# A change to a kernel

A Trainium2 kernel in raw Bass. Each change is traced through the code before it is run; then its result is given, and at the end why.

## The inputs

From the reference program:

~~~python
D_MODEL = 1024
BATCH = 1
SEQ = 1024
DEPTH = 1
CHUNK = 64
EPS = 1e-6
A_HEADS = 8
A_HEAD_DIM = 64
A_WIDTH = A_HEADS * A_HEAD_DIM
A_PAST_CHUNKS = 8
A_BAND = A_PAST_CHUNKS + 1
A_MAX_REL = 128
B_HEADS = 4
B_HEAD_DIM = 128
B_WIDTH = B_HEADS * B_HEAD_DIM
CONV_K = 4
FFN_HIDDEN = ((8 * D_MODEL + 3 * 256 - 1) // (3 * 256)) * 256
N_MOD = 6
IN_SIZES = (A_WIDTH, A_WIDTH, A_WIDTH, 3 * B_WIDTH, B_WIDTH, B_HEADS, B_HEADS, D_MODEL, D_MODEL)
IN_DIM = sum(IN_SIZES)
IN_SPLITS = tuple(int(s) for s in np.cumsum(IN_SIZES)[:-1])
kernel_name = "hybrid_chunk_attn_gated_deltanet_adaln"
_drawn_inputs = setup_inputs
def setup_inputs(seed: int = 0) -> dict:
    key = jax.random.key(seed)
    ks = jax.random.split(key, 18)
    f32 = jnp.float32
    def nrm(k, shape, scale):
        return jax.random.normal(k, shape, f32) * scale
    x = nrm(ks[0], (BATCH, SEQ, D_MODEL), 1.0)
    c = nrm(ks[1], (BATCH, D_MODEL), 1.0)
    w_ada = nrm(ks[2], (DEPTH, D_MODEL, N_MOD * D_MODEL), 0.5 * D_MODEL ** -0.5)
    b_ada = nrm(ks[3], (DEPTH, N_MOD * D_MODEL), 0.02)
    norm1_g = 1.0 + nrm(ks[4], (DEPTH, D_MODEL), 0.02)
    norm2_g = 1.0 + nrm(ks[5], (DEPTH, D_MODEL), 0.02)
    w_in = nrm(ks[6], (DEPTH, D_MODEL, IN_DIM), D_MODEL ** -0.5)
    rel_table = nrm(ks[7], (DEPTH, A_HEADS, 2 * A_MAX_REL + 1), 0.2)
    w_conv = nrm(ks[8], (DEPTH, CONV_K, 3 * B_WIDTH), CONV_K ** -0.5)
    a_log = jnp.log(jax.random.uniform(ks[9], (DEPTH, B_HEADS), f32, 1.0, 16.0))
    dt = jnp.exp(jax.random.uniform(ks[10], (DEPTH, B_HEADS), f32, math.log(1e-3), math.log(1e-1)))
    dt_bias = dt + jnp.log(-jnp.expm1(-dt))
    gdn_norm_g = 1.0 + nrm(ks[11], (DEPTH, B_HEAD_DIM), 0.02)
    w_branch_a = nrm(ks[12], (DEPTH, A_WIDTH, D_MODEL), A_WIDTH ** -0.5)
    w_branch_b = nrm(ks[13], (DEPTH, B_WIDTH, D_MODEL), B_WIDTH ** -0.5)
    w_out = nrm(ks[14], (DEPTH, D_MODEL, D_MODEL), D_MODEL ** -0.5)
    w_ffn_in = nrm(ks[15], (DEPTH, D_MODEL, 2 * FFN_HIDDEN), D_MODEL ** -0.5)
    w_ffn_out = nrm(ks[16], (DEPTH, FFN_HIDDEN, D_MODEL), FFN_HIDDEN ** -0.5)
    final_g = 1.0 + nrm(ks[17], (D_MODEL,), 0.02)
    return {"x": x, "c": c, "w_ada": w_ada, "b_ada": b_ada, "norm1_g": norm1_g,
            "norm2_g": norm2_g, "w_in": w_in, "rel_table": rel_table, "w_conv": w_conv,
            "a_log": a_log, "dt_bias": dt_bias, "gdn_norm_g": gdn_norm_g,
            "w_branch_a": w_branch_a, "w_branch_b": w_branch_b, "w_out": w_out,
            "w_ffn_in": w_ffn_in, "w_ffn_out": w_ffn_out, "final_g": final_g}
def setup_inputs(seed=0):
    import zlib
    import numpy as np
    out = dict(_drawn_inputs(seed))
    spreads = {}
    factors = {'b_ada': 3.085,
     'norm1_g': 8.0,
     'norm2_g': 8.0,
     'rel_table': 8.0,
     'a_log': 3.767,
     'gdn_norm_g': 8.0,
     'final_g': 2.881}
    for name, (base, spread) in spreads.items():
        noise = np.random.default_rng([zlib.crc32(name.encode()), seed]).standard_normal(out[name].shape)
        drawn = base * np.exp(spread * noise) if base else spread * noise
        out[name] = jnp.asarray(drawn.astype(out[name].dtype))
    for name, factor in factors.items():
        out[name] = (out[name] * factor).astype(out[name].dtype)
    return out
~~~

## The kernel

This version passes the check below. Parts that the changes do not touch are left out, as marked.

~~~python
from contextlib import ExitStack
import concourse.bass as bass
from concourse import mybir
F32 = mybir.dt.float32
F32R = mybir.dt.float32r
I32 = mybir.dt.int32
ALU = mybir.AluOpType
ACT = mybir.ActivationFunctionType
AX_X = mybir.AxisListType.X
P = 128
S = 1024
D = 1024
KT = D // P
NT = S // P
HALF = S // 2
EPS = 1e-6
# ... lines 17 to 36 left out
SH1, SC1, GT1, SH2, SC2, GT2 = (8 * n for n in range(6))
# ... lines 38 to 42 left out
    def __init__(self, eng, sem, base=0):
        self.eng, self.sem, self.base, self.n = eng, sem, base, 0
    def link(self, ins):
        ins.then_inc(self.sem, 1)
        self.n += 1
        self.eng.wait_ge(self.sem, self.base + self.n)
def bc(ap, n):
    return ap.unsqueeze(2).broadcast_to([ap.shape[0], ap.shape[1], n])
def bc_mid(ap, n):
    return ap.unsqueeze(1).broadcast_to([ap.shape[0], n, ap.shape[1]])
def heads(ap):
    return ap.rearrange("p (h c) -> p h c", h=B_H)
def rsqrt(ch, eng, v, y, t):
    ch.link(eng.tensor_scalar(t.bitcast(I32), v.bitcast(I32), 1, None, ALU.arith_shift_right))
    ch.link(eng.tensor_scalar(y.bitcast(I32), t.bitcast(I32), -1.0, RSQRT_MAGIC, ALU.mult, ALU.add))
    for _ in range(3):
        ch.link(eng.tensor_tensor(t, y, y, ALU.mult))
        ch.link(eng.scalar_tensor_tensor(t, t, -0.5, v, ALU.mult, ALU.mult))
        ch.link(eng.scalar_tensor_tensor(y, t, 1.5, y, ALU.add, ALU.mult))
RSQRT_LINKS = 11
def hybrid_layer(nc, x, c, w_ada, b_ada, norm1_g, norm2_g, w_in, rel_rev, w_conv, a_log, dt_bias,
                 gdn_norm_g, w_branch_a, w_branch_b, w_out, w_ffn_in, w_ffn_out, final_g, out):
    with ExitStack() as ctx:
# ... lines 66 to 71 left out
        def sem(name):
            return ctx.enter_context(nc.semaphore(name))
# ... lines 74 to 87 left out
        act_hi = sb("act_hi", [P, KT, S], F32R)
        act_lo = sb("act_lo", [P, KT, S], F32R)
        w_raw = sb("w_raw", [P, NR, KT, P])
        w_hi = sb("w_hi", [P, 2, KT, P], F32R)
        w_lo = sb("w_lo", [P, 2, KT, P], F32R)
        est = sb("est", [P, 2, S])
        tmp = sb("tmp", [P, S])
        ident = sb("ident", [P, P])
        ones = sb("ones", [P, P])
        incl = sb("incl", [P, P])
        after = sb("after", [P, P])
# ... lines 99 to 101 left out
        modT = sb("modT", [P, 48])
        gs = sb("gs", [P, KT])
        gs2 = sb("gs2", [P, KT])
        gt1h = sb("gt1h", [P, KT])
# ... lines 106 to 108 left out
        ss = sb("ss", [P, NT])
        rr = sb("rr", [P, NT])
        rt = sb("rt", [P, NT])
# ... lines 112 to 132 left out
        dg0 = tmp[:, :].rearrange("p (t q) -> p t q", t=NT)
        with ExitStack() as st1:
# ... lines 135 to 164 left out
            bias = sbin(st1, "bias", [P, 2, 2 * P])
# ... lines 166 to 174 left out
            a_raw = sbin(st1, "a_raw", [P, 2, KT, P])
# ... lines 176 to 180 left out
        with ExitStack() as st3:
            xT = sbin(st3, "xT", [P, KT, S])
# ... lines 183 to 187 left out
        with ExitStack() as st4:
            sbin(st4, "xT_kept", [P, KT, S])
            frow = sbin(st4, "frow", [P, NT, D])
            gbc = sbin(st4, "gbc", [P, D])
        with ExitStack() as pst:
            ps = [psin(pst, f"ps{n}", [P, S]) for n in range(2)]
            aS = psin(pst, "aS", [P, S])
            aT = psin(pst, "aT", [P, HALF])
            gps = psin(pst, "gps", [P, HALF])
        with ExitStack() as pst2:
            pm = [psin(pst2, f"pm{n}", [P, S]) for n in range(4)]
# ... lines 199 to 208 left out
        xn_ready, hi_ready, lo_ready = sem("xn_ready"), sem("hi_ready"), sem("lo_ready")
        raw_in = [sem(f"raw_in{n}") for n in range(NR)]
        wa_in = sem("wa_in")
        whi_ready, wlo_ready, dense_mm = sem("whi_ready"), sem("wlo_ready"), sem("dense_mm")
# ... lines 213 to 238 left out
            "at_mm", "at_read", "pv_mm", "pv_read", "ya_stored"))
        ya_free, yb_free = sem("ya_free"), sem("yb_free")
        y_in = [sem(f"y_in{n}") for n in range(4)]
        z_in = [sem("z_in0"), sem("z_in1")]
        yz_ready, yhi_ready, ylo_ready = sem("yz_ready"), sem("yhi_ready"), sem("ylo_ready")
# ... lines 244 to 249 stand in the diff
        gth_ready, gu_read, hhi_ready, hlo_ready = sem("gth_ready"), sem("gu_read"), sem("hhi_ready"), sem("hlo_ready")
        gbc_in, ft_mm, ss_read = sem("gbc_in"), sem("ft_mm"), sem("ss_read")
        row_ready, out_stored = sem("row_ready"), sem("out_stored")
        D_CONV, D_A, D_B, D_M, D_O, D_F = 5, 13, 29, 45, 53, 61
        def raw_count(ds, i=0):
# ... lines 255 to 264 left out
        Q_AT = {s: q for q, s in enumerate(GSLOT)}
# ... lines 266 to 280 left out
            return t[:, h * P:(h + 1) * P]
        def ext_skew(h):
            v = ext_d[bass.ds(h, 1), P - 1:P - 1 + P * (EXT - 1)]
            return v.rearrange("a (p n) -> (a p) n", n=EXT - 1)[:, 0:2 * P]
        def diagonal(t, d):
# ... lines 286 to 291 stand in the diff
            def load_unit(ds, i, view, col):
                if ds >= NR:
                    sp.wait_ge(wlo_ready, ds - NR + 1 + 4 * i)
                sp.dma_start(w_raw[:, ds % NR], view[:, :, bass.ds(col, P)]).then_inc(raw_in[ds % NR], 16)
            for row, v in ((V_C, c), (V_ADA, b_ada), (V_N1, norm1_g), (V_N2, norm2_g), (V_NG, gdn_norm_g)):
# ... lines 297 to 305 left out
            def load_ada(n):
                if n >= 2:
                    sp.wait_ge(mod_mm, n - 1)
                for e, col in enumerate((SH1 * P, SC1 * P)):
                    sp.dma_start(adab[:, n % 2, :, e * 256:(e + 1) * 256],
                                 w_ada_v[:, :, col + n * 256:col + (n + 1) * 256]).then_inc(ada_in[n % 2], 16)
# ... lines 312 to 331 left out
            def store_conv(d):
                sp.wait_ge(est_ready, d)
                sp.dma_start(qkvb_d[group(d) * P:(group(d) + 1) * P, :], est[:, d % 2, :])\
# ... lines 335 to 343 left out
            for d in range(2, D_A):
# ... lines 345 to 351 left out
                if d == 8:
                    sp.wait_ge(xT_stored, 16)
                    sp.wait_ge(lo_ready, KT)
# ... lines 355 to 385 left out
            def next_gst(t):
                after_step(t, Q_TV)
                load_gst(t + 1, slice(0, 8), gst_in)
# ... lines 389 to 468 left out
            def projection_b(i, last):
# ... lines 470 to 476 left out
                for e in range(2):
                    sp.dma_start(bias[:, e, :], ext_skew(i * 2 + e)).then_inc(bias_in, 16)
# ... lines 479 to 489 left out
            def load_merge_unit(ds, i):
                sp.wait_ge(wlo_ready, ds - NR + 1 + 4 * i)
# ... lines 492 to 495 left out
            def load_y(k):
                src = ya_d[k * P:(k + 1) * P, :] if k < 4 else yb_d[(k - 4) * P:(k - 3) * P, P:P + S]
                sp.dma_start(yst[:, (k + 1) % 4, :], src).then_inc(y_in[k % 4], 16)
# ... lines 499 to 528 left out
            sp.wait_ge(dense_mm, D_O)
            sp.wait_ge(pair_free, 10)
            sp.dma_start(xT[:, :, :], xT_d.rearrange("(k p) t -> p k t", p=P)).then_inc(xT_in, 16)
# ... lines 532 to 555 left out
            sp.dma_start(gbc[:, :], bass.AP(final_g.tensor, 0, [[0, P], [1, D]])).then_inc(gbc_in, 16)
# ... lines 557 to 561 left out
        def _(pool):
# ... lines 563 to 565 left out
            pool.memset(ident[:, :], 0.0).then_inc(pool_chain, 1)
            pool.memset(ones[:, :], 1.0).then_inc(pool_chain, 1)
# ... lines 568 to 593 left out
            pool.tensor_scalar(ext[:, P - 1:EXT], rrow[:, :], rrow[:, 0:1], 1.0 / SCALE,
                               ALU.subtract, ALU.mult).then_inc(ext_ready, 1)
# ... lines 596 to 599 left out
            def store(ds, i, dst):
# ... lines 601 to 604 left out
                pool.dma_start(dst, est[:, ds % 2, :]).then_inc(est_stored[ds % 2], 16)
# ... lines 606 to 628 left out
            pool.wait_ge(lo_ready, KT)
# ... lines 630 to 664 left out
            def gdn_slot(t, s):
# ... lines 666 to 676 left out
                if q == Q_TV:
# ... lines 678 to 681 left out
                    pool.tensor_tensor(Xm[:, :], Xm[:, :], vn[:, :], ALU.add).then_inc(xm_ready, 1)
# ... lines 683 to 710 left out
        def _(pe):
            for s in (adam_mm, ast_free[0], ast_free[1], gdn_mm, o_mm):
                pe.sem_inc(s, LEAD)
            def dense_k(ds, k, dst, hi, lo, first, last):
                for n, (wt, at) in enumerate(((w_hi, hi), (w_hi, lo), (w_lo, hi))):
                    for h in range(2):
                        cols = slice(h * HALF, (h + 1) * HALF)
                        ins = pe.matmul(dst[:, cols], wt[:, ds % 2, k, :], at[:, cols],
                                        start=(first and n == 0), stop=(last and n == 2))
                return ins
            def unit_k(ds, i, k, dst):
                if k == 0:
                    pe.wait_ge(wlo_ready, ds + 1 + 4 * i)
# ... lines 724 to 728 left out
                if k == KT - 1:
                    ins.then_inc(dense_mm, 1)
            def in_step(k0, k1):
                steps = [(d, k) for k in range(k0, min(k1, 6)) for d in range(2)]
                return steps + [(d, k) for d in range(2) for k in range(max(k0, 6), k1)]
            def units01(n):
                for d, k in in_step(2 * n, 2 * n + 2):
                    if d == 0:
                        pe.wait_ge(lo_ready, k + 1)
                    ins = dense_k(d, k, ps[d], act_hi[:, k, :], act_lo[:, k, :], k == 0, k == 7)
                    if k == 7:
                        ins.then_inc(dense_mm, 1)
# ... lines 741 to 743 left out
            pe.transpose(gps[:, 0:n], vrow[:, :], ident[0:n, 0:n]).then_inc(vecT_mm, 1)
# ... lines 745 to 758 left out
            pe.wait_ge(wlo_ready, 2)
            for n in range(4):
# ... lines 761 to 765 left out
                for q in range(4):
                    col = 8 * (q // 2) + 2 * n + q % 2
# ... lines 768 to 874 left out
            with pe.Fori(0, 4) as i:
                for s in range(32):
# ... lines 877 to 879 left out
                    if s % 4 == 3:
                        a = s // 4
                        pe.wait_ge(asc_ready, i * ADA_PER + a + 3)
                        pe.matmul(aS[:, bass.ds(i * ADA_PER + a, 1)], asc[:, a % 2, :], ones[:, 0:1],
                                  start=True, stop=True).then_inc(adam_mm, 1)
            def attention_slot(i, s):
                for m in range(16):
                    e, qt = divmod(m, NT)
                    nk_ = min(BAND, qt + 1)
                    rows = slice(e * A_D, (e + 1) * A_D)
# ... lines 890 to 895 left out
                    if s == SC_AT[m + 1]:
# ... lines 897 to 901 left out
                        for kt in range(nk_):
                            dst = aT[:, kt * P:(kt + 1) * P] if kt < 4 else fifth(s)
                            ins = pe.transpose(dst, Pm[:, kt * P:(kt + 1) * P], ident[:, :])
# ... lines 905 to 921 left out
                for e in range(2):
                    if s == VT_AT[e]:
# ... lines 924 to 930 left out
                        rows = slice(e * A_D, (e + 1) * A_D)
                        for kt in range(NT):
                            ins = pe.transpose(aT[:, kt * A_D:(kt + 1) * A_D], ast[rows, 2, kt * P:(kt + 1) * P],
                                               ident[rows, rows])
# ... lines 935 to 944 left out
            def merge_k(b, k):
                ins = dense_k(D_M + b, k, pm[2 * (b % 2) + k // 4], y_hi[:, k, :], y_lo[:, k, :],
                              k % 4 == 0, k % 4 == 3)
                if k == 7:
                    ins.then_inc(dense_mm, 1)
            pe.wait_ge(wlo_ready, D_M + 2)
            for b, k in in_step(0, 8):
                pe.wait_ge(ylo_ready, k + 1)
                merge_k(b, k)
            for b in range(2, 8):
                d = D_M + b
                pe.wait_ge(wlo_ready, d + 1)
# ... lines 957 to 963 stand in the diff
                    pe.wait_ge(pair_free, 9)
                if b >= 4:
                    pe.wait_ge(x2_ready, b - 3)
                for k in range(8):
                    if b == 0:
# ... lines 969 to 990 stand in the diff
                    pe.wait_ge(wlo_ready, ds + 1 + 8 * i)
                    if e == 0 and n > 1:
                        pe.wait_ge(gu_read, n + 4 * i if read is None else read)
                    for k in range(KT):
                        ins = dense_k(ds, k, pm[e + (2 if n == 1 else 0)], act_hi[:, k, :], act_lo[:, k, :],
                                      k == 0, k == 7)
                    ins.then_inc(dense_mm, 1)
            def ffn_out(p, i, bs):
                for b in bs:
# ... lines 1000 to 1003 left out
                    dst = pm[2 + b % 2]
                    for e in range(2):
                        for n, (wt, at) in enumerate(((o_hi, h_hi), (o_hi, h_lo), (o_lo, h_hi))):
                            for h in range(2):
                                cols = slice(h * HALF, (h + 1) * HALF)
                                ins = pe.matmul(dst[:, cols], wt[:, e, b * P:(b + 1) * P], at[:, p % 2, e, cols],
                                                start=(e == 0 and n == 0), stop=(e == 1 and n == 2))
                    ins.then_inc(o_mm, 1)
            def ffn_body(n, i, read=None):
                gate_up(2 * n, i, read)
# ... lines 1014 to 1025 stand in the diff
                ffn_body(2, it)
                ffn_body(3, it)
            ffn_body(10, 0)
            ffn_out(10, 0, range(8))
            token_sums(1)
            for t in range(NT):
                if t >= 4:
                    pe.wait_ge(row_ready, t - 3)
# ... lines 1034 to 1040 stand in the diff
        @block.scalar
        def _(act):
            for s in (gdn_read, exp_ready, pv_read, at_read):
                act.sem_inc(s, LEAD)
            def split_hi(ds, i=0):
                act.wait_ge(raw_in[ds % NR], raw_count(ds, i))
                if ds >= 2:
                    act.wait_ge(dense_mm, ds - 1 + 4 * i)
                act.activation(w_hi[:, ds % 2], w_raw[:, ds % NR], ACT.Copy).then_inc(whi_ready, 1)
# ... lines 1050 to 1055 left out
            for t in range(NT):
# ... lines 1057 to 1059 left out
                act.activation(tmp[:, :], xr[:, t % 4, :], ACT.Square, accum_out=ss[:, t:t + 1])\
# ... lines 1061 to 1070 left out
            split_hi(0)
            split_hi(1)
            for n in range(4):
                if n < 3:
                    ada_rows(n + 1)
                for k in (2 * n, 2 * n + 1):
                    act.wait_ge(xn_ready, k + 1)
                    act.activation(act_hi[:, k, :], est[:, k % 2, :], ACT.Identity,
                                   bias=modT[:, SH1 + k:SH1 + k + 1]).then_inc(hi_ready, 1)
# ... lines 1080 to 1089 left out
            def pre_squares(t):
# ... lines 1091 to 1094 left out
                for h in range(B_H):
                    act.activation(hd(junk, h), hd(pk[:, e, 0], h), ACT.Square, accum_out=ssq[:, 0, t, h:h + 1])\
                        .then_inc(ssk_ready, 1)
            def query_squares(t):
# ... lines 1099 to 1104 left out
                for h in range(B_H):
                    ins = act.activation(hd(junk, h), hd((gps, aT)[e], h), ACT.Square,
                                         accum_out=ssq[:, 1, t, h:h + 1])
                ins.then_inc(pre_read[e], 1)
            def evac_conv(ds, i, col, beside=lambda: None):
                act.wait_ge(dense_mm, ds + 1 + 4 * i)
# ... lines 1111 to 1116 left out
                act.activation(est[:, ds % 2, :], ps[ds % 2][:, :], ACT.Copy, scale=col).then_inc(tap_ready, 1)
                split_hi(ds + 2, i)
                beside()
                act.wait_ge(taps_ready, ds + 4 * i)
                act.activation(tmp[:, :], est[:, ds % 2, :], ACT.Tanh).then_inc(th_ready, 1)
            for d in range(D_CONV):
                if d == 0:
                    split_hi(2)
                    act.wait_ge(lo_ready, KT)
                    act.activation(est[0:8, 0, :], ps[0][0:8, :], ACT.Copy).then_inc(ab_read, 1)
# ... lines 1127 to 1134 left out
            act.activation(eg[:, :, :, :].rearrange("p a t h -> p (a t h)"), aS[:, HALF:HALF + 96], ACT.Exp)\
                .then_inc(eg_ready, 1)
            act.wait_ge(lo_ready, KT)
            act.wait_ge(xT_stored, 16)
            for d in range(D_CONV, D_A):
                def beside():
# ... lines 1141 to 1147 left out
                    else:
                        for k in range(KT):
# ... lines 1150 to 1156 left out
            def gdn_read_act(t, q, order=None):
                dst = {Q_TV: vn, Q_T0: Tm, Q_Y5: Tm, Q_Z: zt, Q_W: Tm}.get(q)
                if dst is not None:
                    act.wait_ge(gdn_mm, t * NQ + q + 1 + LEAD)
                    act.activation(dst[:, :], gps[:, :], ACT.Copy).then_inc(gdn_read, 1)
# ... lines 1162 to 1165 left out
                if q == Q_KY:
                    act.wait_ge(gdn_read, t * NQ + Q_AY + 1 + LEAD)
                    for h in range(B_H):
                        act.activation(hd(junk, h), hd(om, h), ACT.Square, accum_out=sso[:, h:h + 1])\
                            .then_inc(sso_ready, 1)
            def evac(ds, i, kind):
                act.wait_ge(dense_mm, ds + 1 + 4 * i)
                act.wait_ge(est_ready, ds - 1 + 4 * i)
                if kind == "z":
                    act.activation(tmp[:, :], ps[ds % 2][:, :], ACT.Tanh, scale=0.5).then_inc(th_ready, 1)
                else:
                    act.wait_ge(conv_stored[ds % 2], 32)
                    act.wait_ge(est_stored[ds % 2], 16 * ((ds - 1) // 2 - 2) + 32 * i)
                    if kind == "copy":
                        act.activation(est[:, ds % 2, :], ps[ds % 2][:, :], ACT.Copy).then_inc(est_ready, 1)
                    else:
                        act.activation(est[:, ds % 2, :], ps[ds % 2][:, :], ACT.Tanh, scale=0.5)\
                            .then_inc(est_ready, 1)
                split_hi(ds + 2, i)
# ... lines 1185 to 1212 left out
            def exp_act(i, s):
                for m in range(16):
                    if s == SC_AT[m]:
                        w = min(BAND, m % NT + 1) * P
                        act.wait_ge(negm_ready, i * 16 + m + 1)
                        act.activation(Pm[:, 0:w], aS[:, 0:w], ACT.Exp, scale=SCALE, bias=negm[:, m % 2:m % 2 + 1],
# ... lines 1219 to 1224 left out
                    exp_act(i, s)
                    if s % 8 == 0 and s:
                        evac(D_B + s // 8 - 1, i, "tanh")
                attention_act(i, 32)
                evac(D_B + 3, i, "tanh")
# ... lines 1230 to 1236 stand in the diff
                act.wait_ge(y_in[k % 4], 16 * (k // 4 + 1))
                if k >= 4:
                    act.wait_ge(yz_ready, k - 3)
                act.activation(y_hi[:, k, :], yst[:, (k + 1) % 4, :], ACT.Copy).then_inc(yhi_ready, 1)
            for b in range(8):
# ... lines 1242 to 1255 stand in the diff
                if ahead:
                    split_hi(ds + 2, 2 * i)
                act.wait_ge(gu_read, n + 4 * i)
                act.activation(est[:, 0, :], pm[2 if n == 1 else 0][:, :], ACT.Tanh, scale=0.5)\
                    .then_inc(gth_ready, 1)
                if ahead:
                    split_hi(ds + 3, 2 * i)
                act.wait_ge(gu_read, n + 1 + 4 * i)
                act.activation(h_hi[:, (n // 2) % 2, n % 2, :], est[:, 1, :], ACT.Copy).then_inc(hhi_ready, 1)
# ... lines 1265 to 1285 left out
        def _(dve):
# ... lines 1287 to 1289 left out
            def split_lo(ds, i=0):
                dve.wait_ge(whi_ready, ds + 1 + 4 * i)
                dve.tensor_tensor(w_lo[:, ds % 2], w_raw[:, ds % NR], w_hi[:, ds % 2].bitcast(F32), ALU.subtract)\
                    .then_inc(wlo_ready, 1)
            dve.wait_ge(act_chain, 1)
            ch.link(dve.scalar_tensor_tensor(cs[:, :], cth[:, :], 1.0, vT[:, V_C:V_C + 8], ALU.add, ALU.mult))
# ... lines 1296 to 1298 left out
            def evac_x(t):
                dve.wait_ge(xt_mm, t + 1)
                dve.tensor_copy(xT0[:, :, t * P:(t + 1) * P], ps[t % 2][:, :].rearrange("p (k q) -> p k q", k=KT))\
                    .then_inc(xt_read, 1)
            def ada_sum(n):
                dve.wait_ge(ada_in[n % 2], 32 * (n // 2 + 1))
                dst = asum[:, n % 2, :]
                ch.link(dve.tensor_scalar(dst, adab[:, n % 2, 0, :], cs[:, 0:1], None, ALU.mult))
                for k in range(1, 5):
                    ins = dve.scalar_tensor_tensor(dst, adab[:, n % 2, k, :], cs[:, k:k + 1], dst,
                                                   ALU.mult, ALU.add)
# ... lines 1310 to 1315 left out
            ch.link(dve.tensor_scalar(ss[:, :], ss[:, :], 1.0 / D, EPS, ALU.mult, ALU.add))
            rsqrt(ch, dve, ss[:, :], rr[:, :], rt[:, :])
            dve.wait_ge(consts_ready, 3)
            dve.tensor_tensor(dg0, bc_mid(ident[:, :], NT), bc(rr[:, :], P), ALU.mult).then_inc(diag_ready, 1)
            dve.wait_ge(xt_read, NT)
            ada_sum(0)
            split_lo(0)
            split_lo(1)
            def norm_scale(k, x_t, gain, rb, n0):
                if k >= 2:
                    dve.wait_ge(lo_ready, n0 + k - 1)
                dve.scalar_tensor_tensor(est[:, k % 2, :], x_t, gain, rb, ALU.mult, ALU.mult).then_inc(xn_ready, 1)
            def norm_lo(k, sh, n0):
                dve.wait_ge(hi_ready, n0 + k + 1)
                dve.scalar_tensor_tensor(act_lo[:, k, :], est[:, k % 2, :], modT[:, sh + k:sh + k + 1],
                                         act_hi[:, k, :].bitcast(F32), ALU.add, ALU.subtract).then_inc(lo_ready, 1)
            def both(v):
                return v.rearrange("p (a k) -> p a k", a=2)
            for n in range(4):
# ... lines 1335 to 1337 left out
                two = slice(2 * n, 2 * n + 2)
                dve.tensor_tensor(both(modT[:, 0:16])[:, :, two], both(gps[:, 0:16])[:, :, two],
                                  both(vT[:, V_ADA:V_ADA + 16])[:, :, two], ALU.add).then_inc(mod_ready, 1)
                dve.wait_ge(mod_ready, n + 1)
                ch.link(dve.scalar_tensor_tensor(gs[:, two], modT[:, SC1 + 2 * n:SC1 + 2 * n + 2], 1.0,
                                                 vT[:, V_N1 + 2 * n:V_N1 + 2 * n + 2], ALU.add, ALU.mult))
                if n == 0:
                    dve.wait_ge(rb_mm, 1)
                for k in (2 * n, 2 * n + 1):
                    norm_scale(k, xT0[:, k, :], gs[:, k:k + 1], aS[:, :], 0)
                for k in (2 * n, 2 * n + 1):
                    norm_lo(k, SH1, 0)
# ... lines 1350 to 1363 left out
            def conv(ds, i, taps):
# ... lines 1365 to 1373 left out
                dve.scalar_tensor_tensor(e, tmp[:, :], 1.0, e, ALU.add, ALU.mult).then_inc(est_ready, 1)
# ... lines 1375 to 1437 left out
            def gdn_dve(t, q):
# ... lines 1439 to 1451 left out
                if q == Q_U6:
                    dve.wait_ge(gdn_mm, done + LEAD)
                    dve.tensor_tensor(Uf[:, :], Um[:, :], gps[:, :], ALU.subtract).then_inc(gdn_read, 1)
                if q == Q_V:
                    dve.wait_ge(gdn_mm, done + LEAD)
                    dve.tensor_tensor(ym[:, :], zt[:, :], gps[:, :], ALU.subtract).then_inc(gdn_read, 1)
                if q == Q_AY:
                    dve.wait_ge(gdn_mm, done + LEAD)
                    dve.tensor_tensor(om[:, :], om[:, :], gps[:, :], ALU.add).then_inc(gdn_read, 1)
# ... lines 1461 to 1466 left out
            def gdn_out(t):
# ... lines 1468 to 1473 left out
                dve.tensor_tensor(heads(on[:, :]), heads(om[:, :]), bc(ro[:, :], P), ALU.mult).then_inc(on_ready, 1)
# ... lines 1475 to 1482 left out
            with dve.Fori(0, 4) as i:
                ch = Chain(dve, vec_chain, i * LINKS_A + base)
                for s in range(32):
                    if s in Q_AT:
                        gdn_dve(i, Q_AT[s])
                    if s % 8 == 0 and s:
                        split_lo(D_A + s // 8 + 1, i)
# ... lines 1490 to 1494 left out
                dve.scalar_tensor_tensor(est[:, (D_A + 3) % 2, :], tmp[:, :], 1.0, ps[(D_A + 3) % 2][:, :],
                                         ALU.add, ALU.mult).then_inc(est_ready, 1)
                split_lo(D_A + 5, i)
# ... lines 1498 to 1501 left out
            dve.tensor_tensor(modT[:, 16:48], aS[:, 0:32], vT[:, V_ADA + 16:V_ADA + 48], ALU.add).then_inc(ada_all, 1)
            dve.wait_ge(ada_all, 1)
            ch.link(dve.scalar_tensor_tensor(gs2[:, :], modT[:, SC2:SC2 + 8], 1.0, vT[:, V_N2:V_N2 + 8],
                                             ALU.add, ALU.mult))
            ch.link(dve.tensor_scalar(gt1h[:, :], modT[:, GT1:GT1 + 8], 0.5, None, ALU.mult))
            ch.link(dve.tensor_scalar(gt2h[:, :], modT[:, GT2:GT2 + 8], 0.5, None, ALU.mult))
            base += ch.n
            def scores_dve(i, m):
# ... lines 1510 to 1513 left out
                ins = dve.tensor_tensor(near, near, bias[:, e, 2 * P - min(w, 2 * P):2 * P], ALU.add)
# ... lines 1515 to 1531 left out
            with dve.Fori(0, 4) as i:
                ch = Chain(dve, vec_chain, i * LINKS_B + base)
                dve.wait_ge(bias_in, i * 32 + 32)
                ch.link(dve.memset(bias[0:A_D, :, 3 * A_D:4 * A_D], NEG))
                for s in range(32):
# ... lines 1537 to 1544 left out
                    if s % 8 == 0 and s:
                        split_lo(D_B + s // 8 + 1, i)
                gdn_out(i + 4)
                split_lo(D_B + 5, i)
# ... lines 1549 to 1555 left out
            def y_lo_part(k):
                dve.wait_ge(yhi_ready, k + 1)
                dve.tensor_tensor(y_lo[:, k, :], yst[:, (k + 1) % 4, :], y_hi[:, k, :].bitcast(F32), ALU.subtract)\
# ... lines 1559 to 1569 left out
            for b in range(8):
                split_lo(D_M + b + 2)
                e = est[:, b % 2, :]
                dve.wait_ge(gate_in, 32 * (b + 1))
                dve.wait_ge(dense_mm, D_M + b + 1)
                ch.link(dve.scalar_tensor_tensor(e, gst2[:, 0, :], 1.0, pm[2 * (b % 2)][:, :], ALU.add, ALU.mult))
                dve.scalar_tensor_tensor(tmp[:, :], gst2[:, 1, :], 1.0, pm[2 * (b % 2) + 1][:, :],
                                         ALU.add, ALU.mult).then_inc(pair_free, 1)
                dve.wait_ge(pair_free, b + 3)
                dve.tensor_tensor(e, e, tmp[:, :], ALU.add).then_inc(merged_ready, 1)
                dve.wait_ge(mhi_ready, b + 1)
                dve.tensor_tensor(act_lo[:, b, :], e, act_hi[:, b, :].bitcast(F32), ALU.subtract)\
# ... lines 1582 to 1613 stand in the diff
                if ahead:
                    split_lo(ds + 2, 2 * i)
                dve.wait_ge(gth_ready, n + 1 + 4 * i)
                ch.link(dve.scalar_tensor_tensor(est[:, 0, :], est[:, 0, :], 1.0, pm[2 if n == 1 else 0][:, :],
                                                 ALU.add, ALU.mult))
                if ahead:
                    split_lo(ds + 3, 2 * i)
                dve.wait_ge(dense_mm, ds + 2 + 8 * i)
                if n >= 2:
                    dve.wait_ge(hhi_ready, n + 4 * i)
                dve.tensor_tensor(est[:, 1, :], est[:, 0, :], pm[3 if n == 1 else 1][:, :], ALU.mult)\
# ... lines 1625 to 1627 left out
                dve.tensor_tensor(h_lo[:, (n // 2) % 2, n % 2, :], est[:, 1, :],
                                  h_hi[:, (n // 2) % 2, n % 2, :].bitcast(F32), ALU.subtract)\
                    .then_inc(hlo_ready, 1)
            def split_o(p, i):
                for e in range(2):
                    dve.wait_ge(ohi_ready, 2 * p + e + 1 + 4 * i)
                    dve.tensor_tensor(o_lo[:, e, :], f_raw[:, e, :], o_hi[:, e, :].bitcast(F32), ALU.subtract)\
                        .then_inc(olo_ready, 1)
            def accumulate(p, i, bs):
                for b in bs:
# ... lines 1638 to 1640 left out
                    dve.scalar_tensor_tensor(xT[:, b, :], pm[2 + b % 2][:, :], gt2h[:, b:b + 1], xT[:, b, :],
                                             ALU.mult, ALU.add).then_inc(po_free, 1)
# ... lines 1643 to 1661 left out
            for b in range(8):
                add_squares(1, b - 1)
                accumulate(10, 0, [b])
            token_rsqrt(1)
            dve.wait_ge(gbc_in, 16)
            for t in range(NT):
                dve.wait_ge(ft_mm, t + 1)
                dve.scalar_tensor_tensor(frow[:, t, :], pm[(t + 1) % 4][:, :], rr[:, t:t + 1], gbc[:, :],
# ... lines 1670 to 1672 left out
def kernel(**inputs):
# ... lines 1674 to 1687 left out
    args.append(nc.dram_tensor("out_0_dram", (S, D), F32, kind="ExternalOutput").ap())
    hybrid_layer(nc, *args)
    r = _run(nc, [arrays], core_ids=[0])
    return r.results[0]["out_0_dram"].reshape(1, S, D)
~~~

## The check

Each version is built for the chip and then run in the instruction-level simulator with its race detector on. The run must end, and the outputs must be finite and agree with the reference within bounds. A version can fail by a data race, a semaphore race, a deadlock, NaN or inf, wrong values, a read of memory that it has not written, or a refusal by the build. The simulator fills memory that was never written with NaN and refuses most reads of bytes that still belong to an earlier tile. The race detector takes semaphore waits and drains, with what follows from them, as order. Queue order serves between TensorE's matmuls and transposes, except in the row-tile case below; on another engine it does not order a compute instruction's write after an earlier compute instruction's read, whatever the distance. It also counts as data races, when nothing orders them, two engines on one PSUM bank and 32-partition quadrant, reads included; two matmuls from different row tiles of one tiling mode into one bank and quadrant; and two Pool instructions in which different Q7 cores both read or both write the same 16 partitions, the cores being counted from each operand's start partition. A wait on an engine's compute instruction covers its earlier compute instructions. Most reads of SBUF or PSUM bytes last written under another tensor's name are refused, padding included.

## Change 1, to the kernel above

~~~diff
--- before.py
+++ after.py
@@ -244,6 +244,7 @@
         gate_in, merged_ready, pair_free = sem("gate_in"), sem("merged_ready"), sem("pair_free")
         mhi_ready, mlo_ready = sem("mhi_ready"), sem("mlo_ready")
         xT_in, x2_ready, sq_ready, sqs_ready = sem("xT_in"), sem("x2_ready"), sem("sq_ready"), sem("sqs_ready")
+        half_mm = sem("half_mm")
         ss2_mm, diag2_ready, rb2_mm = sem("ss2_mm"), sem("diag2_ready"), sem("rb2_mm")
         o_in = [sem("o_in0"), sem("o_in1")]
         ohi_ready, olo_ready, o_mm, po_free = sem("ohi_ready"), sem("olo_ready"), sem("o_mm"), sem("po_free")
@@ -286,6 +287,8 @@
             return heads(t[d * BLK:(d + 1) * BLK, :])[:, :, d * BLK:(d + 1) * BLK]
         def diagonal_d(dram_t, t, d):
             return dram_t[bass.ds(t, 1)].rearrange("a (h d) i j -> (a d) i h j", h=B_H)[d]
+        def half(h):
+            return slice(h * HALF, (h + 1) * HALF)
         block = ctx.enter_context(nc.Block())
         @block.sync
         def _(sp):
@@ -957,7 +960,7 @@
                 pe.wait_ge(pair_free, b + 1)
                 for k in range(8):
                     merge_k(b, k)
-            for b in range(8):
+            for b in range(6):
                 d = D_O + b
                 pe.wait_ge(wlo_ready, d + 1)
                 if b == 0:
@@ -969,22 +972,50 @@
                         pe.wait_ge(mlo_ready, k + 1)
                     ins = dense_k(d, k, pm[b % 4], act_hi[:, k, :], act_lo[:, k, :], k == 0, k == 7)
                 ins.then_inc(dense_mm, 1)
+            def dense_half(ds, h, k, dst):
+                for n, (wt, at) in enumerate(((w_hi, act_hi), (w_hi, act_lo), (w_lo, act_hi))):
+                    ins = pe.matmul(dst[:, half(h)], wt[:, ds % 2, k, :], at[:, k, half(h)],
+                                    start=(k == 0 and n == 0), stop=(k == 7 and n == 2))
+                return ins
+            def half_sums(h):
+                pe.wait_ge(sqs_ready, 6 + h)
+                for n, src in enumerate((tmp[:, :], est[:, 1, :])):
+                    if n:
+                        pe.wait_ge(sq_ready, 8 + 2 * h)
+                    for t in range(4):
+                        col = h * HALF + n * 4 + t
+                        ins = pe.matmul(pm[2][:, col:col + 1], src[:, col - n * 4 - t + t * P:col - n * 4 - t + (t + 1) * P],
+                                        ones[:, 0:1], start=True, stop=True)
+                ins.then_inc(ss2_mm, 1)
+            def half_scales(h):
+                pe.wait_ge(diag2_ready, h + 1)
+                for t in range(4 * h, 4 * h + 4):
+                    ins = pe.matmul(pm[3][:, t * P:(t + 1) * P], ones[:, :], dg0[:, t, :], start=True, stop=True)
+                ins.then_inc(rb2_mm, 1)
+            for b in (6, 7):
+                pe.wait_ge(wlo_ready, D_O + b + 1)
+                pe.wait_ge(x2_ready, b - 3)
+                for k in range(8):
+                    ins = dense_half(D_O + b, 0, k, pm[b % 4])
+                ins.then_inc(half_mm, 1)
+            for b in (6, 7):
+                for k in range(8):
+                    ins = dense_half(D_O + b, 1, k, pm[b % 4])
+                    if (b, k) == (6, 3):
+                        half_sums(0)
+                    if (b, k) == (7, 1):
+                        half_scales(0)
+                ins.then_inc(dense_mm, 1)
             def token_sums(norm):
-                for n, (count, src) in enumerate(((None, tmp[:, :]), (8 * norm + 8, est[:, 1, :]))):
+                for n, (count, src) in enumerate(((None, tmp[:, :]), (10 * norm + 8, est[:, 1, :]))):
                     if count is None:
-                        pe.wait_ge(sqs_ready, 6 * norm + 6)
+                        pe.wait_ge(sqs_ready, 7 * norm + 6)
                     else:
                         pe.wait_ge(sq_ready, count)
                     for t in range(NT):
                         ins = pe.matmul(pm[0][:, n * 8 + t:n * 8 + t + 1], src[:, t * P:(t + 1) * P], ones[:, 0:1],
                                         start=True, stop=True)
                 ins.then_inc(ss2_mm, 1)
-            token_sums(0)
-            pe.wait_ge(x2_ready, 8)
-            pe.wait_ge(diag2_ready, 1)
-            for t in range(NT):
-                ins = pe.matmul(pm[3][:, t * P:(t + 1) * P], ones[:, :], dg0[:, t, :], start=True, stop=True)
-            ins.then_inc(rb2_mm, 1)
             def gate_up(n, i, read=None):
                 for e in range(2):
                     ds = D_F + 2 * n + e
@@ -1014,12 +1045,18 @@
                 ffn_out(n - 1, i, range(4))
                 gate_up(2 * n + 1, i)
                 ffn_out(n - 1, i, range(4, 8))
-            pe.wait_ge(wlo_ready, D_F + 2)
-            for e, k in in_step(0, KT):
-                pe.wait_ge(lo_ready, KT + k + 1)
-                ins = dense_k(D_F + e, k, pm[e], act_hi[:, k, :], act_lo[:, k, :], k == 0, k == 7)
-                if k == 7:
-                    ins.then_inc(dense_mm, 1)
+            for h in range(2):
+                for e in range(2):
+                    pe.wait_ge(wlo_ready, D_F + e + 1)
+                    for k in range(KT):
+                        pe.wait_ge(lo_ready, KT + 8 * h + k + 1)
+                        ins = dense_half(D_F + e, h, k, pm[e])
+                        if h == 0 and (e, k) == (0, 5):
+                            half_sums(1)
+                        if h == 0 and (e, k) == (1, 3):
+                            half_scales(1)
+                    if h:
+                        ins.then_inc(dense_mm, 1)
             gate_up(1, 0)
             ffn_body(1, 0, read=1)
             with pe.Fori(0, 4) as it:
@@ -1034,7 +1071,7 @@
                 if t == 0:
                     pe.wait_ge(po_free, 8 * 11 + 2)
                 if t == 3:
-                    pe.wait_ge(ss_read, 2)
+                    pe.wait_ge(ss_read, 3)
                 for k in range(KT):
                     ins = pe.transpose(pm[(t + 1) % 4][:, k * P:(k + 1) * P], xT[:, k, t * P:(t + 1) * P], ident[:, :])
                 ins.then_inc(ft_mm, 1)
@@ -1230,7 +1267,7 @@
             gdn_read_act(NT, Q_TO, 0)
             def squares(norm, b):
                 if b >= 3:
-                    act.wait_ge(sqs_ready, 6 * norm + b - 2)
+                    act.wait_ge(sqs_ready, 7 * norm + b - 2)
                 act.activation(tmp[:, :] if b == 0 else est[:, b % 2, :], xT[:, b, :], ACT.Square)\
                     .then_inc(sq_ready, 1)
             for k in range(8):
@@ -1242,14 +1279,31 @@
                 split_hi(D_M + b + 2)
                 act.wait_ge(merged_ready, b + 1)
                 act.activation(act_hi[:, b, :], est[:, b % 2, :], ACT.Copy).then_inc(mhi_ready, 1)
-            for b in range(8):
+            for b in range(6):
                 split_hi(D_O + b + 2)
                 act.wait_ge(x2_ready, b + 1)
                 squares(0, b)
+            def half_squares(b, h):
+                act.wait_ge(sqs_ready, b - 2)
+                act.wait_ge(x2_ready, b + 1 + 2 * h)
+                act.activation(est[:, b % 2, half(h)], xT[:, b, half(h)], ACT.Square)\
+                    .then_inc(sq_ready, 1)
+            def half_hi(h, k):
+                act.wait_ge(xn_ready, KT + 8 * h + k + 1)
+                act.activation(act_hi[:, k, half(h)], est[:, k % 2, half(h)], ACT.Identity,
+                               bias=modT[:, SH2 + k:SH2 + k + 1]).then_inc(hi_ready, 1)
+            half_squares(6, 0)
+            half_squares(7, 0)
+            split_hi(D_F)
+            half_squares(6, 1)
+            for k in range(3):
+                half_hi(0, k)
+            split_hi(D_F + 1)
+            half_squares(7, 1)
+            for k in range(3, KT):
+                half_hi(0, k)
             for k in range(KT):
-                act.wait_ge(xn_ready, KT + k + 1)
-                act.activation(act_hi[:, k, :], est[:, k % 2, :], ACT.Identity,
-                               bias=modT[:, SH2 + k:SH2 + k + 1]).then_inc(hi_ready, 1)
+                half_hi(1, k)
             def ffn_hidden(n, i, ahead=True):
                 ds = D_F + 2 * n
                 act.wait_ge(dense_mm, ds + 1 + 8 * i)
@@ -1582,32 +1636,77 @@
                     .then_inc(mlo_ready, 1)
             def add_squares(norm, b):
                 if 1 <= b <= 6:
-                    dve.wait_ge(sq_ready, 8 * norm + b + 1)
+                    dve.wait_ge(sq_ready, 10 * norm + b + 1)
                     if b > 1:
-                        dve.wait_ge(sqs_ready, 6 * norm + b - 1)
+                        dve.wait_ge(sqs_ready, 7 * norm + b - 1)
                     dve.tensor_tensor(tmp[:, :], tmp[:, :], est[:, b % 2, :], ALU.add).then_inc(sqs_ready, 1)
             def token_rsqrt(norm):
-                dve.wait_ge(ss2_mm, norm + 1)
+                dve.wait_ge(ss2_mm, 2 * norm + 1)
                 ch.link(dve.tensor_copy(rt[:, :], pm[0][:, 8:16]))
                 dve.tensor_tensor(ss[:, :], pm[0][:, 0:8], rt[:, :], ALU.add).then_inc(ss_read, 1)
-                dve.wait_ge(ss_read, norm + 1)
+                dve.wait_ge(ss_read, 2 * norm + 1)
                 ch.link(dve.tensor_scalar(ss[:, :], ss[:, :], 1.0 / D, EPS, ALU.mult, ALU.add))
                 rsqrt(ch, dve, ss[:, :], rr[:, :], rt[:, :])
             dve.wait_ge(xT_in, 16)
-            for b in range(8):
+            for b in range(6):
                 split_lo(D_O + b + 2)
                 add_squares(0, b - 1)
                 dve.wait_ge(dense_mm, D_O + b + 1)
                 dve.scalar_tensor_tensor(xT[:, b, :], pm[b % 4][:, :], gt1h[:, b:b + 1], xT[:, b, :],
                                          ALU.mult, ALU.add).then_inc(x2_ready, 1)
-            token_rsqrt(0)
-            dve.tensor_tensor(dg0, bc_mid(ident[:, :], NT), bc(rr[:, :], P), ALU.mult).then_inc(diag2_ready, 1)
-            dve.wait_ge(rb2_mm, 1)
+            add_squares(0, 5)
+            def half_x2(b, h):
+                dve.wait_ge(*((half_mm, b - 5) if h == 0 else (dense_mm, D_O + b + 1)))
+                dve.scalar_tensor_tensor(xT[:, b, half(h)], pm[b % 4][:, half(h)], gt1h[:, b:b + 1], xT[:, b, half(h)],
+                                         ALU.mult, ALU.add).then_inc(x2_ready, 1)
+            def half_add(h):
+                dve.wait_ge(sq_ready, 7 + 2 * h)
+                dve.wait_ge(sqs_ready, 5)
+                dve.tensor_tensor(tmp[:, half(h)], tmp[:, half(h)], est[:, 0, half(h)], ALU.add)\
+                    .then_inc(sqs_ready, 1)
+            def half_rsqrt(h):
+                two = slice(4 * h, 4 * h + 4)
+                sums = pm[2][:, h * HALF:h * HALF + 8]
+                dve.wait_ge(ss2_mm, h + 1)
+                ch.link(dve.tensor_copy(rt[:, two], sums[:, 4:8]))
+                dve.tensor_tensor(ss[:, two], sums[:, 0:4], rt[:, two], ALU.add).then_inc(ss_read, 1)
+                dve.wait_ge(ss_read, h + 1)
+                ch.link(dve.tensor_scalar(ss[:, two], ss[:, two], 1.0 / D, EPS, ALU.mult, ALU.add))
+                rsqrt(ch, dve, ss[:, two], rr[:, two], rt[:, two])
+                dve.tensor_tensor(dg0[:, two], bc_mid(ident[:, :], 4), bc(rr[:, two], P), ALU.mult)\
+                    .then_inc(diag2_ready, 1)
+            def half_norm(h, k):
+                j = KT + 8 * h + k
+                if k == 0:
+                    dve.wait_ge(rb2_mm, h + 1)
+                if k >= 2:
+                    dve.wait_ge(lo_ready, j - 1)
+                if k < KT:
+                    dve.scalar_tensor_tensor(est[:, k % 2, half(h)], xT[:, k, half(h)], gs2[:, k:k + 1],
+                                             pm[3][:, half(h)], ALU.mult, ALU.mult).then_inc(xn_ready, 1)
+                if k:
+                    dve.wait_ge(hi_ready, j)
+                    dve.scalar_tensor_tensor(act_lo[:, k - 1, half(h)], est[:, (k - 1) % 2, half(h)],
+                                             modT[:, SH2 + k - 1:SH2 + k], act_hi[:, k - 1, half(h)].bitcast(F32),
+                                             ALU.add, ALU.subtract).then_inc(lo_ready, 1)
+            half_x2(6, 0)
+            half_x2(7, 0)
+            half_add(0)
+            half_rsqrt(0)
+            half_x2(6, 1)
+            split_lo(D_F)
+            for k in range(3):
+                half_norm(0, k)
+            half_x2(7, 1)
+            half_add(1)
+            for k in range(3, 6):
+                half_norm(0, k)
+            split_lo(D_F + 1)
+            half_rsqrt(1)
+            for k in range(6, KT + 1):
+                half_norm(0, k)
             for k in range(KT + 1):
-                if k < KT:
-                    norm_scale(k, xT[:, k, :], gs2[:, k:k + 1], pm[3][:, :], KT)
-                if k:
-                    norm_lo(k - 1, SH2, KT)
+                half_norm(1, k)
             dve.sem_inc(po_free, 2)
             def ffn_hidden(n, i, ahead=True, between=lambda: None):
                 ds = D_F + 2 * n
~~~

### Trace

1. Hunks in order.
- New semaphore `half_mm`; helper `half(h)`, columns `h*512:(h+1)*512`, one bank of a `pm` tile.
- PE: the out-projection loop shrinks to b=0..5. Units 6 and 7 run by halves (`dense_half`) into `pm[2]`, `pm[3]`, with `half_sums` (writes `pm[2]`, reads `tmp`, `est[:,1]`) and `half_scales` (writes `pm[3]`, reads `dg0`) between. `token_sums` gets new counts; `token_sums(0)`, `pe.wait_ge(x2_ready, 8)` and the broadcast block go.
- PE: the first FFN pair runs by halves into `pm[0]`, `pm[1]`; the `ss_read` wait becomes 3.
- ACT: `squares` count; `half_squares`, `half_hi`; `split_hi(61)`, `split_hi(62)` move.
- DVE: new counts; `half_x2`, `half_add`, `half_rsqrt`, `half_norm`; `split_lo(61)`, `split_lo(62)` move.

2. Counts for norm 0. `x2_ready`: 1..6 full, 7=(6,0), 8=(7,0), 9=(6,1), 10=(7,1). `half_squares` waits `b+1+2h` = 7, 8, 9, 10: matches. `sq_ready`: 6 full, then 7, 8, 9, 10 in the same order; `half_add` waits 7, 9 and `half_sums` waits 8, 10. `sqs_ready`: b=1..5 give 5, `half_add` gives 6 and 7; `half_sums` waits `6+h`. Totals 10 and 7 fit `10*norm` and `7*norm`: `token_sums(1)` waits 13 (7+6) and 18 (10+8). `ss2_mm` and `ss_read` reach 2, then 3 in norm 1. `xn_ready`, `hi_ready`, `lo_ready` run 9..16 for h=0 and 17..24 for h=1, in k order on each engine.

3. Can two increments meet one wait? `half_mm`, `dense_mm`, `ss2_mm`, `rb2_mm` come from matmuls only; the Trainium skill, "TensorE: Matmul & The Clock Gate", states that matmuls complete in program order. `ins` in the b loop is not overwritten by `half_sums`, whose `ins` is local. `dense_mm` reaches 60, 61 at (6,1), (7,1) and 62, 63 at the FFN halves h=1, as before. Each other semaphore has one incrementing engine.

4. Deadlock walk. PE (6,0) needs `wlo_ready` 60, `x2_ready` 3; (7,0) needs 61 and 4; the b=4, 5 trips supply them. At (6,3) `half_sums(0)` needs `sqs_ready` 6, `sq_ready` 8: DVE `half_x2(6,0)`, `(7,0)`, `half_add(0)` need only `half_mm` 1, 2 and ACT's first half square. At (7,1) `half_scales(0)` needs `diag2_ready` 1 from `half_rsqrt(0)`, which needs `ss2_mm` 1. ACT `split_hi(61)` waits `dense_mm` 60, posted at the end of (6,1); DVE `half_x2(6,1)`, `split_lo(61)` follow. `half_norm(0,0..2)` needs `rb2_mm` 1; it waits `hi_ready` 9, 10, given by `half_hi(0,0..1)`; `half_hi(0,2)` needs `xn_ready` 11, given by k=2. `split_hi(62)` waits `dense_mm` 61. DVE k=3..5 reaches `lo_ready` 13, `xn_ready` 14, then `split_lo(62)`. PE e=0, k=0..5 needs `lo_ready` 9..14.

5. That last value needs care. `half_norm(0,k)` posts the low part of k-1: k=1 gives 9, k=5 gives 13. `lo_ready` 14 comes at k=6. PE at `(h,e,k)=(0,0,5)` runs `pe.wait_ge(lo_ready, KT + 8*h + k + 1)` = 14 before `dense_half`, and only after that calls `half_sums(1)`, which posts `ss2_mm` 2. DVE's order is `for k in range(3, 6): half_norm(0, k)`, `split_lo(D_F + 1)`, `half_rsqrt(1)`, `for k in range(6, KT + 1)`. `half_rsqrt(1)` begins with `dve.wait_ge(ss2_mm, h + 1)` = 2. So DVE waits for `ss2_mm` 2 before issuing `half_norm(0,6)`, the sole source of `lo_ready` 14, and PE waits for 14 before `half_sums(1)`.

6. The base of `lo_ready` is checked against the passing code. `norm_lo(k, SH1, 0)` runs eight times in norm 1, leaving 8; the removed wait `lo_ready, KT + k + 1` with `norm_lo(k-1, SH2, KT)` agrees. No other printed line increments it. Recount: `half_norm(0,0)` no increment; k=1→9, 2→10, 3→11, 4→12, 5→13. The inner wait `j - 1` at k=5 is 12, consistent. `ss2_mm`: only `half_sums(0)` before this point, value 1. The cycle holds on every schedule: PE needs 14 with 13 posted, DVE needs 2 with 1 posted.

7. Races that could be met before the cycle. `pm[2]` (6,0) overwrite: `x2_ready` 3 covers the b=2 read of both banks; `pm[3]` likewise with 4. `half_x2(6,0)` reads bank 0 of `pm[2]` while PE writes `pm[3]` bank 0 or `pm[2]` bank 1: different banks. `half_sums(0)` writes `pm[2]` columns 0..7 after `sqs_ready` 6, later on DVE than `half_x2(6,0)`. Its `start=True` clears bits of bank 0 only, per the Trainium skill, "PSUM — Partial Sum Buffer", while the open group of (6,1) sits in bank 1. The source slice reduces to `h*512 + t*128`, in range.

8. `half_rsqrt(0)` writes `dg0[:, 0:4]` = `tmp[:, 0:512]`; PE's reads of it are covered by `ss2_mm` 1. The last `rsqrt` link waits before the `dg0` product. `ss`, `rt` writes follow earlier chain waits. `half_scales(0)` writes `pm[3]` bank 0 after `diag2_ready` 1, behind `half_x2(7,0)`. `half_norm(0,*)` reads that bank while PE writes bank 1 for (7,1); `half_x2(7,1)` waits `dense_mm` 61.

9. `est` reuse. `half_squares(6,0)` writes `est[:,0,half0]` after `sqs_ready` 4, the b=4 add. `(7,0)` waits 5, the b=5 add. `half_norm(0,0)` overwrites `est[:,0,half0]`, last read by `half_add(0)`: the chain waits in `half_rsqrt(0)` cover it. `half_norm(0,1)` overwrites `est[:,1,half0]`, read by PE in `half_sums(0)`: `ss2_mm` 1. For k≥2 the wait `lo_ready j-1` covers the DVE read of k-2 and, through `hi_ready`, ACT's. `half_add(0)` and `half_add(1)` follow add b=5 by `sqs_ready` 5.

10. `act_hi[:,k,half0]` is rewritten by `half_hi(0,k)` while PE (7,1) reads half 1 only; the half-0 reads ended at `half_mm` 2, which DVE waited before `xn_ready` 9. `act_lo` is the same. Weight slot 1: `split_hi(61)` waits `dense_mm` 60, after both halves of unit 59; `split_lo` follows `whi_ready`. FFN e=0 writes `pm[0]` after `lo_ready` 9, behind the DVE reads at b=4. The loads behind `raw_in` are left out; their printed wait is `wlo_ready` at `ds-NR+1`, which earlier splits give.

11. Legality. New DVE operations take at most one PSUM tensor input each; ACT reads SBUF; matmul outputs stay inside one bank; `half` is defined before the block. One more semaphore is small growth. One-column matmuls use fp32 SBUF operands and a 4-byte PSUM output.

12. Weighing. Steps 7 to 10 find every access ahead of the cycle ordered, and step 11 gives no ground for refusal. The cycle of steps 5 and 6 is certain: PE should stop at `lo_ready` 14 in the first FFN half, DVE at `ss2_mm` 2 in `half_rsqrt(1)`, ACT at `xn_ready` 15. The run is forecast to deadlock.

Verdict before the run: it deadlocks (chance of passing: 3 in 100).

### Result

The version deadlocked.

~~~text
DeadlockException: Deadlock detected!
simulate(): machine quiescent with 64 timeline(s) still parked — deadlock:
  core 0 I-4404: parked on SemWait { wait: SyncWait { sync_type: semaphore, id: 131, ant_name: Some("lo_ready"), wait_mode: sem_ge_imm, wait_value: Some(14), wait_reg: None }, receive_overhead_ns: 29 }
  core 0 I-6939: parked on SemWait { wait: SyncWait { sync_type: semaphore, id: 129, ant_name: Some("xn_ready"), wait_mode: sem_ge_imm, wait_value: Some(15), wait_reg: None }, receive_overhead_ns: 8 }
[cut]
~~~

## Trying a fix

Steps 5 and 6 already found this fault. I-4404 is parked at `lo_ready` 14, which PE needs before its `half_sums(1)`; I-6939 is ACT at `xn_ready` 15, which `half_norm(0, 6)` must post. PE must post `ss2_mm` 2 while only `lo_ready` 13 is needed.

~~~diff
--- before.py
+++ after.py
@@ -1052,5 +1052,5 @@
                         pe.wait_ge(lo_ready, KT + 8 * h + k + 1)
                         ins = dense_half(D_F + e, h, k, pm[e])
-                        if h == 0 and (e, k) == (0, 5):
+                        if h == 0 and (e, k) == (0, 4):
                             half_sums(1)
                         if h == 0 and (e, k) == (1, 3):
~~~

At (0, 4) PE needs `lo_ready` 13, posted by `half_norm(0, 5)`, and `half_sums(1)` finds `sqs_ready` 7 and `sq_ready` 10 already due. DVE then passes `half_rsqrt(1)` and posts 14 to 16. `half_scales(1)` needs only those and `diag2_ready` 2. Bank 1 of `pm[2]` is written behind `half_x2(6, 1)`, and `est[:, 1]` is reused behind `ss2_mm` 2. The second half, never reached before, and left-out counts remain the risk, a modest one. Chance of passing: 85 in 100.

The patched version passed the check.

The pass confirms that moving the call to `(0, 4)` ends the deadlock and that the check finds no fault behind it; the patched version was not run on a chip. The patch cures the fault and gives up no part of the change. DVE could instead issue `half_norm(0, 6)` before `half_rsqrt(1)`; that was not run. The forecast's "needs only those and `diag2_ready` 2" is false: at `(1, 3)` PE has also waited for `wlo_ready` 63.

## Why change 1 failed

The rule comes from the code: the loop that posts the low part of k-1 on trip k lags by one, so a call that the other engine awaits between two trips must stand behind no later count. Before the change, `token_sums(0)` and the broadcast came ahead of every wait of the first FFN pair.

A chip would hang too (not run): the Trainium skill, "Debugging Trainium Hangs", names unsatisfiable semaphore waits as a cause of hangs.

The trace in hindsight. Step 5 decided it, with the recount in step 6, and both hold. The message confirms the forecast stops of PE and ACT; the DVE stop is not in the printed part.

Step 3 is false in one sentence: "Each other semaphore has one incrementing engine". `est_ready` and `gdn_read` each have two, ACT and DVE. The sentence holds for the semaphores that the new code adds or recounts. Step 4 is also false in one clause: the b=4, 5 trips supply `wlo_ready` 60 and 61, but `x2_ready` 3 and 4 come from the b=2, 3 trips. Both values are still posted in time, so the walk is unaffected.

Step 10 rested on left-out lines for the loads behind `raw_in`, and step 6 on no left-out line incrementing `lo_ready`. The pass of the patched version is consistent with both. The trace named no second fault, and the run showed none.

To carry over. When a producer call is placed inside another loop on one engine, list the waits that precede it there and check that no value they need is posted only behind a wait for that producer. Count with the lag of a loop that posts part k-1 on trip k.
